# A change to a kernel

A Trainium2 kernel in raw Bass. Each change is traced through the code before it is run; then its result is given, and at the end why.

## The inputs

From the reference program:

~~~python
D_MODEL = 1024
BATCH = 1
SEQ = 512
DEPTH = 1
D_MIX = D_MODEL
D_S5 = D_MIX // 2
S5_GROUP = 16
N_S5_GROUPS = D_S5 // S5_GROUP
S5_STATE = 64
D_GDN = D_MIX - D_S5
GDN_HEAD_DIM = 128
N_GDN_HEADS = D_GDN // GDN_HEAD_DIM
CONV_WIDTH = 4
CHUNK = 64
D_IN = D_S5 + 4 * D_GDN + 2 * N_GDN_HEADS
N_EXPERT_GROUPS = 4
EXPERTS_PER_GROUP = 8
N_EXPERTS = N_EXPERT_GROUPS * EXPERTS_PER_GROUP
TOP_K_IN_GROUP = 2
D_EXPERT = D_MODEL // 4
N_MOD = 6
EPS = 1e-6
POOL_WIDTH = D_MODEL // 2
POOL_GROUPS = 4
POOL_GROUP_DIM = POOL_WIDTH // POOL_GROUPS
POOL_WINDOWS = (2, 4, 8, 16)
LRU_WIDTH = D_MODEL
LRU_HEADS = 16
LRU_HEAD_DIM = LRU_WIDTH // LRU_HEADS
RG_C = 8.0
IN_COLS = POOL_WIDTH + 2 * LRU_WIDTH + 2 * D_MODEL
N_GROUPS = 4
EXP_PER_GROUP = 4
N_EXP = N_GROUPS * EXP_PER_GROUP
TOP_K = 2
D_EXPERT_2 = D_MODEL // 2
_drawn_inputs = setup_inputs
def setup_inputs(seed=0):
    out = dict(first_inputs(seed))
    for name, value in second_inputs(seed + 1).items():
        if name != "x":
            out[name + "_2"] = value
    return out
def setup_inputs(seed=0):
    import zlib
    import numpy as np
    out = dict(_drawn_inputs(seed))
    spreads = {}
    factors = {'norm1_g': 4.548,
     'norm2_g': 3.514,
     'lam_re': 200.0,
     'lam_im': 3.611,
     'log_step': 3.437,
     's5_b_re': 6.56,
     's5_b_im': 21.31,
     's5_c_re': 4.607,
     's5_c_im': 21.588,
     'w_glu': 4.769,
     'b_glu': 55.818,
     'gdn_norm_g': 5.109,
     'norm1_g_2': 3.65,
     'pool_scale_2': 4.949,
     'conv_b_2': 2.999,
     'rg_b_r_2': 32.185,
     'rg_b_i_2': 8.0,
     'norm2_g_2': 2.743,
     'router_group_b_2': 5.149,
     'router_expert_b_2': 24.968,
     'norm_f_g_2': 22.9}
    for name, (base, spread) in spreads.items():
        noise = np.random.default_rng([zlib.crc32(name.encode()), seed]).standard_normal(out[name].shape)
        drawn = base * np.exp(spread * noise) if base else spread * noise
        out[name] = jnp.asarray(drawn.astype(out[name].dtype))
    for name, factor in factors.items():
        out[name] = (out[name] * factor).astype(out[name].dtype)
    return out
~~~

## The kernel

This version passes the check below. Parts that the changes do not touch are left out, as marked.

~~~python
from contextlib import ExitStack
import concourse.bass as bass
from concourse import mybir
F32 = mybir.dt.float32
I32 = mybir.dt.int32
U32 = mybir.dt.uint32
ALU = mybir.AluOpType
ACT = mybir.ActivationFunctionType
AX = mybir.AxisListType
P = 128
T = 512
NT = T // P
D = 1024
KD = D // P
HALF = 512
# ... lines 16 to 18 left out
CH = 64
# ... lines 20 to 25 left out
COLS = [("c", 8), ("s5_d", 4), ("b_glu", 4), ("conv_w", 48), ("gdn_g", 1), ("lam_re", 16), ("lam_im", 16),
# ... lines 27 to 32 left out
ADA0, NADA = 0, 4
IN0, NIN = 4, 5
# ... lines 35 to 43 left out
RING = 4
SLOT = 4096
UNIT = 6144
NU = 6
# ... lines 48 to 51 left out
class Experts:
    def __init__(self, tag, NE, NG, EG, HV, F, runs, slots, early, later, router, bias, gu, dn, gate, x_rows, y_rows,
# ... lines 54 to 62 left out
        self.base = [P // 4 * tiles.index(x) for x in range(NE)]
# ... lines 64 to 67 left out
        rows = [tiles[4 * i:4 * i + 4] for i in range(self.NP)]
        self.units = [(x, v) for row in rows for x in dict.fromkeys(row) if x < F for v in range(HV)][0:NU]
        self.steps, self.last, self.ups, self.downs = [], [], [], []
# ... lines 71 to 75 left out
        self.last = [0] * len(self.units)
        for row in rows:
            width = width_of(row)
            for v in range(HV):
                pieces = []
                for x in dict.fromkeys(row):
                    n = self.units.index((x, v))
                    self.last[n] = len(self.steps)
                    first = 32 * row.index(x)
# ... lines 85 to 121 left out
        self.eng, self.sem, self.n = eng, sem, 0
# ... lines 123 to 126 left out
    def link(self, ins):
        self.eng.wait_ge(self.sem, self.mark(ins))
# ... lines 129 to 146 left out
def over(ap, k):
    return ap.unsqueeze(2).to_broadcast([ap.shape[0], ap.shape[1], k])
def rows_of(ap, k):
    return ap.unsqueeze(1).to_broadcast([ap.shape[0], k, ap.shape[1]])
class Stream:
    def __init__(self, m, src):
        self.m, self.src, self.stop = m, src, len(src)
    def load(self, sp, lo, hi):
        for n in range(lo, min(hi, self.stop)):
            s, dst = n % RING, self.m.ring[:, n % RING, :]
            if self.src[n] is None:
                continue
            if n >= RING:
                sp.wait_ge(self.m.w_free[s], self.frees(n - RING))
            src = self.src[n]
            if n in LATE:
# ... lines 163 to 168 stand in the diff
        return self.loads(n) // 16
    def wait(self, pe, n):
        pe.wait_ge(self.m.w_ready[n % RING], self.loads(n))
    def free(self, ins, n):
        ins.then_inc(self.m.w_free[n % RING], 1)
    def wait_used(self, eng, n):
        eng.wait_ge(self.m.w_free[n % RING], self.frees(n))
# ... lines 176 to 182 left out
def token_mixer(nc, m, d, s5, g):
    with ExitStack() as ctx:
        sem = lambda name: ctx.enter_context(nc.semaphore(f"s5_{name}"))
        buf = m.spare.rearrange("p (n t) -> p n t", n=4)
        by_time = lambda ap: ap.rearrange("p (j n) -> p n j", j=4)
        ps = m.mix_ps
# ... lines 189 to 191 left out
        to_rows, rows, bu, rotated, x_out, y_mm, gel, to_ch, ch = \
            (sem(n) for n in ("torows", "rows", "bu", "rot", "x", "ymm", "gel", "toch", "ch"))
# ... lines 194 to 204 left out
        sq, length = cos_at.rearrange("p (b n) -> p b n", b=4), cos_at[:, 0:HALF]
# ... lines 206 to 222 left out
        half = [slice(0, CH), slice(CH, P)]
# ... lines 224 to 228 left out
        sqd, ssum, rec, root, lens, normed = (sem(n) for n in ("sqd", "ssum", "rec", "root", "lens", "normed"))
        grows, scores, diff, dec, egr, qd, x1, xi_ps, xi_ev = \
            (sem(n) for n in ("grows", "scores", "diff", "dec", "egr", "qd", "x1", "xips", "xiev"))
        cmr, cx, w_ev, upd, done, zs = (sem(n) for n in ("cmr", "cx", "wev", "upd", "done", "zs"))
# ... lines 233 to 235 left out
        b_rows, g_cols = m.big[0:NADA, 0:HALF], m.big[0:KD, 1536:1664]
        part = m.big[:, 2560:3584].rearrange("p (r n) -> p r n", r=2)
        fold = m.big[:, 3840:3968]
        bin_t = m.big[:, 3968:6016].rearrange("p (i r c) -> p i r c", i=NS5, r=2)
        eye2, by_row = m.big[:, 6016:6080], m.big[:, 6080:6096].rearrange("p (q r) -> p q r", r=4)
        shift, scale = m.big[:, 6096:6104], m.big[:, 6104:6112]
# ... lines 242 to 248 left out
        c_bc = m.mods[:, 3584:3840].rearrange("p (k n) -> p k n", k=KD)
# ... lines 250 to 253 left out
        (STEP, XR, RHO1, TH, K, R, HS, SN, BRE, BIM, DEN, CR, CI, RHO, TURN, T3, T0, T1, T2, T4) = \
            (sc[:, n, :] for n in range(20))
        x_ps, tp = ps[:, 4:6, :], ps[:, 6:8, :]
# ... lines 257 to 264 stand in the diff
        mod_ev, scale2_r, rows_st, shift_in, gate_in = (sem(n) for n in ("modev", "scale2", "rowsst", "shin", "gatein"))
        of_pair = lambda ap: ap.rearrange("p (n h) -> p n h", h=G16)
        by_lag = lambda ap, lags: ap.rearrange("p i (k h) -> p i k h", k=lags)
        def product_of(eng, n):
            if n % 4 == 3:
                m.stream.wait_used(eng, IN0 + n // 4)
# ... lines 271 to 274 left out
        first_slot, second_slot = (m.ring[:, (IN0 + n) % RING, :] for n in (1, 2))
# ... lines 276 to 282 left out
        def block_of(q, a, b):
            w = m.ring[:, (IN0 + q) % RING, :].rearrange("p (k n) -> p k n", k=KD)
            return w[:, 4 * b:4 * b + 4, 2 * a * P:2 * (a + 1) * P]
        def multiplied(eng, q, what):
            if what == "p4":
                m.stream.wait_used(eng, IN0 + q)
# ... lines 289 to 292 left out
        def moved_out(eng, q, what):
            eng.wait_ge(rows, 4 + ((3, "p1"), (4, "p1"), (4, "p5")).index((q, what)) + 1)
        def summed(eng, q, what):
            names = [(3, n) for n in ("t1", "s1", "t2", "s2", "s4", "t4", "s3", "t3")] + [(4, n) for n in ("s1", "s2", "s4", "s3")]
            eng.wait_ge(perm_own, 16 + names.index((q, what)) + 1)
        with nc.Block() as block:
            @block.sync
            def _(sp):
# ... lines 301 to 307 stand in the diff
                m.stream.load(sp, IN0 + RING, LATE[0])
                m.stream.load(sp, LATE[2], LATE[2] + 1)
                multiplied(sp, 4, "p3")
                sp.wait_ge(conv, 12)
                m.stream.load(sp, LATE[1], LATE[1] + 1)
                m.stream.wait_used(sp, IN0 + 4)
                sp.wait_ge(done, 10)
                m.stream.load(sp, LATE[0], LATE[0] + 1)
                m.stream.load(sp, LATE[3], LATE[7])
                m.stream.load(sp, OUT0, OUT0 + 2)
                m.stream.load(sp, LATE[7], LATE[7] + 1)
# ... lines 319 to 329 left out
            def _(pool):
# ... lines 331 to 337 left out
                st.link(pool.memset(fold, 0.0))
                for g in range(4):
                    pool.memset(fold[32 * g:32 * g + 1, :], 1.0).then_inc(fold_ready, 1)
# ... lines 341 to 346 stand in the diff
                st.link(pool.memset(m.upto[:], 1.0))
                st.link(pool.affine_select(out=m.upto[:], in_=m.upto[:], compare_op=ALU.is_ge, fill=0.0, base=0,
# ... lines 349 to 353 left out
                for n in range(6):
# ... lines 355 to 357 left out
                    st.link(pool.memset(mk, 1.0))
                    st.link(pool.affine_select(out=v, in_=v, compare_op=ALU.is_ge, fill=0.0, base=0,
                                               pattern=[[-2 * b, P // (2 * b)], [0, 2 * b]], channel_multiplier=1))
# ... lines 361 to 374 stand in the diff
                    c = (8 - 4 * h + n % 4) * HALF
                    pool.dma_start(late_rows[h][g:g + 32, :], d["b_ada"][0, c:c + HALF].partition_broadcast(32)).then_inc(bias_in, 16)
# ... lines 377 to 384 left out
                m.stream.wait_used(pool, IN0 + 1)
                m.stream.wait(pool, IN0 + 3)
                pool.tensor_tensor(t1, b_of[0, 1], b_of[0, 0], ALU.subtract).then_inc(perm_own, 1)
                pool.tensor_tensor(*v_sums["s1"]).then_inc(perm_own, 1)
                summed(pool, 3, "t1")
                pool.tensor_tensor(t2, b_of[1, 1], t1, ALU.subtract).then_inc(perm_own, 1)
                m.stream.wait_used(pool, IN0 + 2)
                summed(pool, 3, "s1")
                pool.tensor_tensor(*v_sums["s2"]).then_inc(perm_own, 1)
                summed(pool, 3, "s2")
                pool.tensor_tensor(*v_sums["s4"]).then_inc(perm_own, 1)
                summed(pool, 3, "t2")
                pool.tensor_tensor(t4, b_of[1, 0], t2, ALU.subtract).then_inc(perm_own, 1)
                pool.tensor_tensor(*v_sums["s3"]).then_inc(perm_own, 1)
                pool.tensor_tensor(t3, b_of[1, 1], b_of[0, 1], ALU.subtract).then_inc(perm_own, 1)
                m.stream.wait(pool, IN0 + 4)
                multiplied(pool, 3, "p5")
                pool.tensor_tensor(*z_sums["s1"]).then_inc(perm_own, 1)
                multiplied(pool, 3, "p6")
                summed(pool, 4, "s1")
                pool.tensor_tensor(*z_sums["s2"]).then_inc(perm_own, 1)
                multiplied(pool, 3, "p3")
                summed(pool, 4, "s2")
                pool.tensor_tensor(*z_sums["s4"]).then_inc(perm_own, 1)
                pool.tensor_tensor(*z_sums["s3"]).then_inc(perm_own, 1)
# ... lines 410 to 422 left out
            def _(dve):
# ... lines 424 to 465 left out
                for k in range(KD):
                    dve.tensor_scalar(c_bc[:, k, :], m.ones[:, 0:32], c_act[:, k:k + 1], None, ALU.mult).then_inc(cb_done, 1)
# ... lines 468 to 508 left out
                dve.wait_ge(squared, NT)
                st.link(ts(ms[:], m.ss[:], 1.0 / D, EPS, ALU.mult, ALU.add))
                dve.reciprocal(ms[:], ms[:]).then_inc(inverse, 1)
# ... lines 512 to 530 left out
                def times_power(to, re, im, k, minus):
                    st.link(tt(to(0), re, over(pr(k), G16), ALU.mult))
                    st.link(tt(tb, im, over(pi(k), G16), ALU.mult))
                    st.link(tt(to(0), to(0), tb, ALU.subtract))
                    st.link(tt(to(1), re, over(pi(k), G16), ALU.mult))
                    st.link(tt(tb, im, over(pr(k), G16), ALU.mult))
                    if minus:
                        return stt(to(1), to(1), -1.0, tb, ALU.mult, ALU.subtract)
                    return tt(to(1), to(1), tb, ALU.add)
# ... lines 540 to 543 left out
                end.then_inc(bin_in, 1)
                dve.wait_ge(bin_in, 1)
                dve.wait_ge(skip_ps, 1)
# ... lines 547 to 556 stand in the diff
                    dve.tensor_scalar(m.a_t[:, k, :], m.a_t[:, k, :], scale[:, k:k + 1], shift[:, k:k + 1], ALU.mult, ALU.add)\
                       .then_inc(a_done, 1)
                st.link(dve.tensor_reduce(s5.fold8[:], m.ident[:].rearrange("p (a e) -> p e a", a=4)[:, 0:8, :], AX.X, ALU.add))
# ... lines 560 to 570 left out
                tt(v3(AD), gates[:, :, 0:4], rows_of(row_at(m.rows, "dt_bias"), NT), ALU.add).then_inc(gv, 1)
# ... lines 572 to 595 left out
                end.then_inc(taps_r, 1)
                dve.wait_ge(gc, 1)
                st.link(dve.tensor_copy(GC, ps[:, 5, 64:80]))
                tt(DT, ps[:, 5, 80:96], GC, ALU.subtract).then_inc(gcd, 1)
                st.link(dve.tensor_copy(s5.of_time.rearrange("p j (g h) -> p j g h", g=2),
                                        m.ident[:].rearrange("p (g j h) -> p j g h", g=2, j=4)))
                tt(m.level[:, :, 0:CH], m.level[:, :, 0:CH], m.level[:, :, CH:P], ALU.add).then_inc(lvc, 1)
                dve.wait_ge(lvc, 1)
                tt(upto_c, m.upto[:, 0:CH], m.upto[:, CH:P], ALU.add).then_inc(lvc, 1)
                tt(eye_c, m.ident[:, 0:CH], m.ident[:, CH:P], ALU.add).then_inc(lvc, 1)
                for r in range(2):
                    st.link(dve.memset(pairs(s5.x[:, r, :])[:, :, 0], 0.0))
                def c11(q):
                    (to, moved), _ = ([r[:, :, h] for h in half_t] for r in rows_at[q])
                    moved_out(dve, q, "p1")
                    multiplied(dve, q, "p2")
                    tt(to, moved, both_p(1), ALU.add).then_inc(x_out, 1)
                def u2(q):
                    (_, moved), (to, _) = ([r[:, :, h] for h in half_t] for r in rows_at[q])
                    multiplied(dve, q, "p6")
                    tt(to, moved, both_p(3), ALU.add).then_inc(x_out, 1)
                def u4(q):
                    (_, to), (sums, p5) = ([r[:, :, h] for h in half_t] for r in rows_at[q])
# ... lines 619 to 624 left out
                    tt(to, sums, p5, ALU.add).then_inc(x_out, 1)
                def c12(q):
                    (_, to), _ = ([r[:, :, h] for h in half_t] for r in rows_at[q])
                    multiplied(dve, q, "p3")
                    added_up(dve, q, "u4")
                    tt(to, to, both_p(0), ALU.add).then_inc(x_out, 1)
                def u3(q):
                    _, (to, _) = ([r[:, :, h] for h in half_t] for r in rows_at[q])
                    multiplied(dve, q, "p7")
                    tt(to, to, both_p(1), ALU.add).then_inc(x_out, 1)
                def c22(q):
                    _, (sums, to) = ([r[:, :, h] for h in half_t] for r in rows_at[q])
                    added_up(dve, q, "u3")
                    tt(to, sums, both_p(2) if q == 3 else to, ALU.add).then_inc(x_out, 1)
                def c21(q):
# ... lines 640 to 642 left out
                    tt(to, to, both_p(3 if q == 3 else 0), ALU.add).then_inc(x_out, 1)
# ... lines 644 to 651 left out
                def bounded(t):
                    rows = h4(ps[:, 4 + 3 * (t % 2), :])
# ... lines 654 to 677 left out
                def update(i):
# ... lines 679 to 681 left out
                    if lv < 5:
                        both = xx[:, t].rearrange("p x h n -> p (x h n)")
                        tt(both, both, b, ALU.subtract).then_inc(done, 1)
# ... lines 685 to 825 left out
            def _(act):
# ... lines 827 to 843 left out
                def silu(n):
                    act.wait_ge(conv, n + 1)
                    to, o = (channels(n), channels(n, tap_sum(n))) if n < 8 else (tap_sum(n), tap_sum(n))
                    act.activation(to, o, ACT.Silu).then_inc(sil, 1)
# ... lines 848 to 853 left out
                def length_of(n):
                    if n >= 4:
                        act.wait_ge(ssum, n - 3)
                    act.activation(channels(n, sq[:, n % 4, :]), channels(n), ACT.Square).then_inc(sqd, 1)
                def block_out(q, what):
                    bank, home, h = (0, 0, 1) if what == "p1" else (2, 1, 1)
                    multiplied(act, q, what)
                    act.activation(rows_at[q][home][:, :, half_t[h]], both_p(bank), ACT.Copy).then_inc(rows, 1)
# ... lines 862 to 867 left out
                def tokens_out(t):
# ... lines 869 to 871 left out
                    for h in range(NH):
                        n, c = slice(h * P, (h + 1) * P), 4 * t + h
                        act.activation(k_tail[:, t, n], ps[:, 7, n], ACT.Copy, scale=EKT[:, c:c + 1]).then_inc(vk_ev, 1)
# ... lines 875 to 881 left out
                act.dma_start(b_rows, d["b_ada"].rearrange("o (n c) -> (o n) c", c=HALF)[0:NADA]).then_inc(rows_ready, 16)
                act.dma_start(m.rows[:], d["rows"].partition_broadcast(P)).then_inc(rows_ready, 16)
                act.dma_start(g_cols, d["norm1_g"].rearrange("(k n) -> k n", n=P)).then_inc(rows_ready, 16)
# ... lines 885 to 892 left out
                own.link(act.activation(s5.half_pi[:], m.ones[:, 0:1], ACT.Copy, scale=TWO_PI / 4))
# ... lines 894 to 897 left out
                def scaled_in(t):
                    if t >= 2:
                        act.wait_ge(turned, 2 * t - 2)
                    act.activation(x_n[:, t % 2, :], m.x[:, t, :], ACT.Copy, scale=rstd[:, t:t + 1]).then_inc(scaled, 1)
                def turned_out(t):
                    for h in range(2):
                        act.wait_ge(turned, 2 * t + h + 1)
                        act.activation(m.a_t[:, 4 * h:4 * h + 4, t * P:(t + 1) * P],
                                       x_ps[:, h, :].rearrange("p (k n) -> p k n", k=4), ACT.Copy).then_inc(a_out, 1)
                def part_out(n):
                    m.stream.wait_used(act, ADA0 + n)
                    if n >= 2:
                        act.wait_ge(folded, n - 1)
                    act.activation(part[:, n % 2, :], ps[:, n % 2, :], ACT.Copy).then_inc(ev, 1)
                act.wait_ge(m.x_in, 16)
                for t in range(NT):
                    if t:
                        act.wait_ge(squared, t)
                    act.activation(squares_of_x, m.x[:, t, :], ACT.Square, accum_out=m.ss[:, t:t + 1]).then_inc(squared, 1)
                act.wait_ge(inverse, 1)
                act.activation(rstd[:], ms[:], ACT.Sqrt).then_inc(rooted, 1)
                part_out(0)
                act.wait_ge(rooted, 1)
                scaled_in(0)
                scaled_in(1)
                turned_out(0)
                scaled_in(2)
# ... lines 925 to 932 stand in the diff
                act.wait_ge(gm, 1)
                act.activation(partial, ps[:, 3, :], ACT.Copy).then_inc(gp, 1)
# ... lines 935 to 942 left out
                own.link(act.activation(NAB, NAB, ACT.Exp, scale=-1.0))
                own.link(act.activation(SP, NAB, ACT.Ln, bias=1.0))
                act.activation(EA[:, 0:NH], row_at(m.rows, "a_log"), ACT.Exp).then_inc(ga, 1)
                channels_out(1)
                act.wait_ge(angle, 1)
                own.link(act.activation(s5.sin, s5.cos, ACT.Sin, scale=TWO_PI))
                own.link(act.activation(s5.cos, s5.cos, ACT.Abs))
                act.activation(s5.cos, s5.cos, ACT.Sin, scale=-TWO_PI, bias=s5.half_pi[:]).then_inc(waves, 1)
# ... lines 951 to 992 left out
                act.activation(length, length, ACT.Sqrt).then_inc(root, 1)
# ... lines 994 to 1038 left out
                for c in range(8):
                    t, s = c // 2, half[1 - c % 2]
# ... lines 1041 to 1058 left out
            def _(pe):
                def bank_free(n):
                    if n >= 4:
                        pe.wait_ge(conv, n - 3)
                    else:
                        pe.wait_ge(copied, n + 1)
# ... lines 1065 to 1077 stand in the diff
                        m.stream.free(last, c)
                    else:
                        last.then_inc(mm, 1)
# ... lines 1081 to 1086 left out
                def p1(q):
                    m.stream.wait(pe, IN0 + q)
# ... lines 1089 to 1137 left out
                def inputs(q):
                    pe.wait_ge(rows, 4)
# ... lines 1140 to 1163 left out
                def turn_back(q):
# ... lines 1165 to 1167 left out
                    for j in range(4):
                        for i in range(4):
                            last = pe.matmul(back[32 * i:32 * i + 32, j * P:(j + 1) * P], s5.of_time[:, j, :], m.u_t[:, q, i * P:(i + 1) * P],
                                             start=True, stop=True)
                    last.then_inc(to_ch, 1)
                def chunk_ends():
                    pe.wait_ge(gv, 2)
                    pe.matmul(ps[:, 5, 64:80], m.upto[:], G, start=True, stop=True)
                    pe.matmul(ps[:, 5, 80:96], m.same[:], G, start=True, stop=True)
                    for a in range(2):
                        last = pe.matmul(ps[:, 5, 96 + 16 * a:112 + 16 * a], m.same[:, CH * a:CH * a + 1].to_broadcast([P, P]), G,
                                         start=True, stop=True)
                    last.then_inc(gc, 1)
                def add_squares(n):
# ... lines 1182 to 1185 left out
                    pe.matmul(ps[o, 4, :], m.strip[:, 31 - n // 4:63 - n // 4], sq[:, n % 4, :], start=(n < 4), stop=(n >= 4))\
                      .then_inc(ssum, 1)
                def spread(n):
                    o, c = slice(32 * (n % 4), 32 * (n % 4) + 32), 32 * (n % 4) + n // 4
                    pe.wait_ge(root, 1)
                    if n >= 4:
                        pe.wait_ge(normed, 4)
                    pe.matmul(ps[:, 4 + n % 4, :], m.ident[o, c:c + 1].to_broadcast([32, P]), length[o, :], start=True, stop=True)\
                      .then_inc(lens, 1)
                def score(t):
# ... lines 1196 to 1203 left out
                    for h in range(NH):
                        n, c = slice(h * P, (h + 1) * P), 4 * t + h
                        last = pe.matmul(ps[:, ba, n], G[:, c:c + 1].to_broadcast([P, P]), m.upto[:], start=True, stop=True)
# ... lines 1207 to 1226 left out
                def first(i):
# ... lines 1228 to 1234 left out
                    if lv > 1:
                        pe.wait_ge(done, i - 3)
# ... lines 1237 to 1241 left out
                def second(i):
                    lv, t = steps[i]
                    pe.wait_ge(w_ev, i + 1)
                    if i >= 3:
                        pe.wait_ge(done, i - 2)
# ... lines 1247 to 1265 left out
                def values(t):
# ... lines 1267 to 1270 left out
                    elif t == 1:
                        pe.wait_ge(done, 20)
# ... lines 1273 to 1284 left out
                def glu(lo, hi):
                    w = m.ring[:, GLU0 % RING, 0:2048].rearrange("p (k n) -> p k n", k=4)
                    for n in range(lo, hi):
                        q, k = n // 4, n % 4
                        if n == 0:
                            m.stream.wait(pe, GLU0)
# ... lines 1291 to 1315 left out
                def attend(c):
                    t, s, o = c // 2, half[c % 2], half[1 - c % 2]
# ... lines 1318 to 1335 left out
                def mixed(q, lo, hi):
                    if lo == 4:
                        m.stream.wait(pe, OUT0 + q)
                        pe.wait_ge(o_q, 6 + q)
                        pe.wait_ge(fin, 2)
                    w = m.ring[:, (OUT0 + q) % RING, :].rearrange("p (k n) -> p k n", k=KD)
                    for k in range(lo, hi):
                        if k < 4:
                            pe.wait_ge(yout, k + 1)
                        pe.matmul(ps[:, 2 + q, :], m.y_t[:, k, 0:P], w[:, k, :], start=(k == 4), stop=(k == 3))
# ... lines 1346 to 1356 stand in the diff
                    for j in range(4):
                        last = pe.matmul(tp[:, 0, 0:NS5], s5.perm[:, j, :], m.big[:, 6080:6096], start=(j == 0), stop=(j == 3))
                    last.then_inc(skip_ps, 1)
                def turn_bin(b):
                    pe.wait_ge(bin_in, 1)
                    pe.wait_ge(skip_out, 1)
                    if b >= 2:
                        pe.wait_ge(bin_out, b - 1)
                    for i in range(4 * b, 4 * b + 4):
                        for r in range(2):
                            for g in range(2):
                                s, o = slice(CH * g, CH * g + CH), CH * (2 * (i % 4) + r)
                                last = pe.matmul(tp[s, b % 2, o:o + CH], bin_t[s, i, r, :], m.ident[s, s], start=True, stop=True)
                    last.then_inc(bin_turned, 1)
# ... lines 1371 to 1379 left out
                def turn(t):
                    pe.wait_ge(scaled, t + 1)
                    for h in range(2):
                        if t:
                            pe.wait_ge(a_out, 2 * t - 1 + h)
                        for k in range(4):
                            c = 4 * h + k
# ... lines 1387 to 1403 stand in the diff
                    m.stream.wait(pe, LATE[i])
                    if i == 0:
# ... lines 1406 to 1408 left out
                    w = m.ring[:, LATE[i] % RING, :].rearrange("p (c k n) -> p c k n", c=4, k=2)
                    for k in range(2):
                        for c in range(4):
                            o = slice(32 * c, 32 * c + 32)
                            last = pe.matmul(late_bank[h][o, :], c_bc[:, 2 * j + k, :], w[:, c, k, :],
                                             start=(j == 0 and k == 0), stop=(j == 3 and k == 1))
                    m.stream.free(last, LATE[i])
                def warm_up(n):
                    pe.wait_ge(const, 2)
                    pe.wait_ge(par, 16)
                    for _ in range(n):
                        pe.matmul(ps[:, 2, :], m.ident[:], m.par[:, KD:KD + HALF], start=True, stop=True)
                def unread(*widths):
                    for n in widths:
                        pe.matmul(ps[:, 2, 0:n], m.ident[:], m.x[:, 0, 0:n], start=True, stop=True)
# ... lines 1424 to 1433 left out
                    last.then_inc(gf, 1)
                warm_up(7)
# ... lines 1436 to 1460 stand in the diff
                product(1)
                taps_of(0)
# ... lines 1463 to 1563 left out
def load_up(sp, m, c, n, job):
# ... lines 1565 to 1567 left out
    src = c.gu[job] if isinstance(job, int) else c.gu[bass.ds(job, 1)].rearrange("o p n -> (o p) n")
# ... lines 1569 to 1572 left out
def load_down(sp, m, c, n, job):
# ... lines 1574 to 1576 left out
    src = c.dn[job] if isinstance(job, int) else c.dn[bass.ds(job, 1)].rearrange("o p n -> (o p) n")
# ... lines 1578 to 1582 left out
    for n, part in parts:
# ... lines 1584 to 1588 left out
def mix_and_route(nc, m, c, chunk0, gate, scale, shift, g_src, mixer, ctx, x):
    NE, NG, EG, F, NR, NP = c.NE, c.NG, c.EG, c.F, c.NR, c.NP
    NL, NS = NG + NE, NP + EXTRA
    sem = lambda name: ctx.enter_context(nc.semaphore(f"{c.tag}r_{name}"))
    sb = lambda name, shape, dt=F32: ctx.enter_context(nc.sbuf_tensor(f"{c.tag}r_{name}", shape, dt))
    ps = x.ps
    mm, sc, ev, kept, sq, inv, root = (sem(n) for n in ("mm", "sc", "ev", "kept", "sq", "inv", "root"))
    a_ready, tr, ev_a, ev_v, flat_lg, lg_out, logit, g_in = \
        (sem(n) for n in ("a", "tr", "eva", "evv", "lt", "lo", "lg", "gin"))
# ... lines 1598 to 1600 left out
        (sem(n) for n in ("ready", "both", "cnt", "small", "spread", "rank", "hot", "tab", "own", "ex", "wide", "ord"))
    first_hot, half = sem("fhot"), sem("half")
    x.kept = kept
    a_done, chosen, own_t = x.exps, x.chosen, sem("ownt")
# ... lines 1605 to 1608 left out
    if g_src is not None:
        scale = m.mods[:, 4 * D:5 * D]
# ... lines 1611 to 1618 left out
    fold = slots[:].rearrange("p t e -> p (t e)")[:, 0:NL]
    gpen = sb("gpen", [P, NT, NG])
    w_lg = at(m.par, c.router).rearrange("p (k n) -> p k n", k=KD)
    cols = m.route_cols
# ... lines 1623 to 1626 left out
    (GMAX, GI, PSUM_, V1, I1, V2, I2, E2, R, DV) = (one[:, n, :] for n in range(10))
# ... lines 1628 to 1632 left out
    first = list(dict.fromkeys(who for who, _ in c.units[0:NU] if c.base[who] < P))
# ... lines 1634 to 1675 left out
        for ap, pat, base, chan in ((iot[:], [[1, 32]], 0, 0), (iot_m[:], [[1, 32]], -64, 0),
                                    (row_of[:].rearrange("p (q a b) -> p q a b", q=4, a=8), [[32, 4], [1, 8], [8, 4]], 0, 0),
                                    (ids[:], [[P, NT], [T, 2]], -8192, 1), (e_col[:], [[0, 1]], 0, 1),
                                    (steps4[:], [[P, 4]], 0, 0)):
# ... lines 1680 to 1842 left out
    def vector(dve):
        st = Steps(dve, own)
        tt, ts, stt, red = dve.tensor_tensor, dve.tensor_scalar, dve.scalar_tensor_tensor, dve.tensor_reduce
# ... lines 1846 to 1872 left out
        def turned(t):
# ... lines 1874 to 1998 left out
        st = Steps(dve, own_t)
        ts, stt = dve.tensor_scalar, dve.scalar_tensor_tensor
# ... lines 2001 to 2010 left out
def gather(pool, m, c, i):
    to = m.y_t[:].rearrange("p k n -> p (k n)").rearrange("p (b n) -> p b n", b=4)[:, i % 2, :]
    pool.indirect_dma_start(to, None, c.x_rows, bass.IndirectOffsetOnAxis(c.token[:, i:i + 1], 0), bounds_check=T - 1,
                            oob_is_err=False).then_inc(c.got[i % 2], 16)
def experts(nc, m, c, tail_of, ctx, x):
    HV, NP, NJ = c.HV, c.NP, len(c.steps)
    sem = lambda name: ctx.enter_context(nc.semaphore(f"{c.tag}x_{name}"))
    sb = lambda name, shape, dt=F32: ctx.enter_context(nc.sbuf_tensor(f"{c.tag}x_{name}", shape, dt))
# ... lines 2019 to 2022 left out
    hs, h, ht, ps, tr, xa, xd = x.hs, x.h, x.ht, x.ps, x.tr, x.xa, x.xd
    ovf, in_x = sb("ovf", [1, 1 + EXTRA]), sb("in_x", [1, 2, c.NE])
    sl, hr, htr, hte, ya, yd, own, listed, complete = \
        (sem(n) for n in ("sl", "hr", "htr", "hte", "ya", "yd", "own", "lst", "complete"))
# ... lines 2027 to 2089 left out
    def tensor(pe):
        def turn(i):
            pe.wait_ge(c.got[i % 2], 16 * ((i + 1) // 2))
            pe.wait_ge(xa, i)
            pe.wait_ge(xd, i)
            for k in range(KD):
                last = pe.transpose(ps[:, k // 4, (k % 4) * P:(k % 4 + 1) * P], xg[:, i % 2, k * P:(k + 1) * P], m.ident[:])
            last.then_inc(tr, 1)
# ... lines 2098 to 2195 left out
    def vector(dve):
        st = Steps(dve, own)
        tt, ts, stt, red = dve.tensor_tensor, dve.tensor_scalar, dve.scalar_tensor_tensor, dve.tensor_reduce
        (PSUM_, E2, R) = (c.one[:, n, :] for n in (2, 7, 8))
# ... lines 2200 to 2216 left out
        def picks(l):
            slot, first = x.weight[:, 2], float((NP - L) * P)
# ... lines 2219 to 2267 left out
def overflow(nc, m, c, x, ctx):
    sem = lambda name: ctx.enter_context(nc.semaphore(f"{c.tag}o_{name}"))
    sb = lambda name, shape, dt=F32: ctx.enter_context(nc.sbuf_tensor(f"{c.tag}o_{name}", shape, dt))
    HV, NP, NJ = c.HV, c.NP, len(c.steps)
    wg = m.units[:, 3, 0:SLOT].rearrange("p (k n) -> p k n", k=KD)
    wd = m.units[:, 3, SLOT:UNIT].rearrange("p (k n) -> p k n", k=2)
    xg, ysb, xt, hs, h, ht, ps = m.units[:, 2, 0:D], m.units[:, 2, D:2 * D], x.xt, x.hs, x.h, x.ht, x.ps
    idx, to, dest = sb("idx", [P, 1], U32), sb("to", [P, 1], U32), sb("dest", [P, 2], U32)
    got = c.got_over
    stored = c.stored_over
    clean, wr, wr2, idx_r, tr, xe, up, sl, hr, htr, hte, down, ye = \
        (sem(n) for n in ("clean", "wr", "wr2", "idx", "tr", "xe", "up", "sl", "hr", "htr", "hte", "dn", "ye"))
# ... lines 2280 to 2282 left out
    def tiles(eng, body, before, behind=None):
# ... lines 2284 to 2291 left out
    def sync(sp):
# ... lines 2293 to 2308 left out
        def behind():
            rows = c.y_rows.rearrange("(k t p) n -> t p k n", k=2, t=NT)
# ... lines 2311 to 2393 left out
    def vector(dve):
# ... lines 2395 to 2397 left out
        def body(i):
# ... lines 2399 to 2401 left out
            if c.gate is not None:
                dve.wait_ge(down, i * HV + HV)
                for q in range(2):
                    cols = slice(q * HALF, (q + 1) * HALF)
# ... lines 2406 to 2419 left out
def load_rows(sp, c, y):
    rows = c.y_rows.rearrange("(k t p) n -> t p k n", k=2, t=NT)
# ... lines 2422 to 2429 left out
def last_rows(pe, c, x, sem):
    first = c.NP - c.KEPT
    def add(t, q, l):
        half = slice(q * HALF, (q + 1) * HALF)
# ... lines 2434 to 2458 left out
def combine_and_store(nc, m, c, x, ctx, d):
    sem = lambda name: ctx.enter_context(nc.semaphore(f"{c.tag}c_{name}"))
# ... lines 2461 to 2465 left out
    g_in, done, own, sq, inv, root, scaled, fin_a, fin_v, stored, most, last = \
        (sem(n) for n in ("g", "done", "own", "sq", "inv", "root", "z", "fina", "finv", "stored", "most", "last"))
# ... lines 2468 to 2502 left out
    def vector(dve):
        st = chain
        stt, ts, tt = dve.scalar_tensor_tensor, dve.tensor_scalar, dve.tensor_tensor
        def scale(t, q):
# ... lines 2507 to 2533 left out
def second_mixer(m, d):
# ... lines 2535 to 2544 left out
    cols = lambda ap, k: {(a, b): ap[:, a * k:(a + 1) * k, 1 - b, :] for a in range(2) for b in range(2)}
    first = offset_of("b_re")
# ... lines 2547 to 2551 left out
def combine_and_project(nc, m, c, x, ctx, d, s):
    N = NIN2 * 4
    sem = lambda name: ctx.enter_context(nc.semaphore(f"p2_{name}"))
    sb = lambda name, shape: ctx.enter_context(nc.sbuf_tensor(f"p2_{name}", shape, F32))
    pz, ps = x.ps[:, 0:4, :], x.ps[:, 4:8, :]
# ... lines 2557 to 2564 left out
    g_in, added, scaled, sq_x, sq_z, inv, root, a_ready, tr, ev, fin = \
        (sem(n) for n in ("g", "add", "z", "sqx", "sqz", "inv", "root", "a", "tr", "ev", "fin"))
    part = lambda n: m.mods[:, n * T:(n + 1) * T]
# ... lines 2568 to 2571 left out
    own, pown, sums_r, conv, gmm, ra, aa, sq, mu_r, mu_q, pin, pmm, pev, ca, cv, cnt_r, xdone = \
        (sem(n) for n in ("own", "pown", "sums", "conv", "gmm", "ra", "aa", "sq", "mur", "muq", "pin", "pmm",
                          "pev", "ca", "cv", "cnt", "xd"))
# ... lines 2575 to 2648 left out
    def tensor(pe):
        def turn(t):
            pe.wait_ge(a_ready, t + 1)
            for k in range(KD):
                last = pe.transpose(x.ps[:, 2 * t + k // 4, (k % 4) * P:(k % 4 + 1) * P], y[t][:, 1, k * P:(k + 1) * P], m.ident[:])
            last.then_inc(tr, 1)
# ... lines 2655 to 2663 left out
        def gates_of(q):
# ... lines 2665 to 2667 left out
            for k in range(2):
                for h in range(2):
                    rows, to = head[h], head[h if k == 0 else 1 - h]
# ... lines 2671 to 2679 left out
        def part(bank, left, right):
# ... lines 2681 to 2753 left out
    def scalar(act):
        st = Steps(act, sq)
# ... lines 2756 to 2767 left out
        def turned(t):
# ... lines 2769 to 2852 left out
    def gpsimd(pool):
        st = Steps(pool, pown)
# ... lines 2855 to 2878 left out
        def average(g):
# ... lines 2880 to 2882 left out
            src, dst = w2, w3
            for k in range(g + 1):
# ... lines 2885 to 2887 left out
                src, dst = dst, src
# ... lines 2889 to 2918 left out
    def vector(dve):
        st = Steps(dve, own)
        tt, ts, stt = dve.tensor_tensor, dve.tensor_scalar, dve.scalar_tensor_tensor
        def scale(t):
# ... lines 2923 to 3040 left out
class Merge:
    def __init__(self, m, c, s, sem, ps, a0, a1):
        self.m, self.s, self.ps = m, s, ps
        self.mm, self.added, self.moved, self.weights, self.done, self.own = \
# ... lines 3045 to 3065 left out
    def block(self, w, u, a, b):
        ap = self.m.ring[:, self.chunk(w, u) % RING, :]
        n, k = (D, 2) if w == "a" else (HALF, 4)
        first = (HALF * u if w == "a" else 0) + 2 * P * a
# ... lines 3070 to 3085 left out
    def part(self, pe, w, u, bank, left, right):
# ... lines 3087 to 3118 left out
        last = self.part(pe, w, u, 3, self.block(w, u, 1, 1), t[4])
# ... lines 3120 to 3156 left out
    def vector(self, dve):
        st = Steps(dve, self.own)
# ... lines 3159 to 3168 left out
        def gated(w, u, r, n):
            rows = self.sums[w, u][r][:, :, n]
# ... lines 3171 to 3216 left out
        sem = lambda name: ctx.enter_context(nc.semaphore(f"{c.tag}_{name}"))
# ... lines 3218 to 3224 left out
        x.ps = m.mix_ps if gate is not None else ctx.enter_context(nc.psum_tensor(f"{c.tag}_ps", [P, 8, HALF], F32))
        x.tr, x.xa, x.xd, x.chosen, x.order_r, x.exps = (sem(n) for n in ("tr", "xa", "xd", "tok", "ord", "ad"))
# ... lines 3227 to 3252 left out
def program(nc, d):
    with ExitStack() as ctx:
        sb = lambda name, shape, dt=F32: ctx.enter_context(nc.sbuf_tensor(name, shape, dt))
        sem = lambda name: ctx.enter_context(nc.semaphore(name))
# ... lines 3257 to 3259 left out
        d["y_rows"] = nc.dram_tensor("y_rows", (2 * T, D), F32, kind="Internal").ap()
# ... lines 3261 to 3265 left out
        m.ring = m.store[:, 0:RING * SLOT].rearrange("p (s n) -> p s n", s=RING)
# ... lines 3267 to 3269 left out
        m.rows = sb("rows", [P, NROW])
        m.ident, m.ones, m.tri = sb("ident", [P, P]), sb("ones", [P, P]), sb("tri", [P, P])
        masks = sb("masks", [P, D])
# ... lines 3273 to 3277 left out
        m.w_ready = [sem(f"w_ready{n}") for n in range(RING)]
        m.w_free = [sem(f"w_free{n}") for n in range(RING)]
# ... lines 3280 to 3283 left out
        with nc.semaphore("first_of_phases") as first:
# ... lines 3285 to 3288 left out
        src = [d["w_ada"][n] for n in range(NADA)] + [d["w_in"][n] for n in range(NIN)] + late[0:4] + [d["w_glu"]] + late[4:8]
# ... lines 3290 to 3293 left out
        m.stream = Stream(m, src)
# ... lines 3295 to 3344 left out
def _layouts(i):
# ... lines 3346 to 3358 left out
    cols = dict(
# ... lines 3360 to 3369 left out
    half = lambda w: w.reshape(16, D, 2, 256).transpose(0, 2, 1, 3).reshape(32, D, 256)
    dn = lambda w: f(w.reshape(32, 2, P, D).transpose(0, 2, 1, 3).reshape(32, P, 2 * D))
    heads = lambda w: w.reshape(8, P, 64).transpose(1, 0, 2).reshape(P, -1)
    return dict(
        x=f(i["x"][0].reshape(NT, P, D).transpose(1, 0, 2)),
        cols=f(np.concatenate([cols[n].reshape(P, k) for n, k in COLS], 1)),
        rows=f(np.concatenate([i["a_log"][0], i["dt_bias"][0], i["router_group_b_2"][0], i["router_expert_b_2"][0]])),
# ... lines 3377 to 3397 left out
~~~

## The check

Each version is built for the chip and then run in the instruction-level simulator with its race detector on. The run must end, and the outputs must be finite and agree with the reference within bounds. A version can fail by a data race, a semaphore race, a deadlock, NaN or inf, wrong values, a read of memory that it has not written, or a refusal by the build. The simulator fills memory that was never written with NaN and refuses most reads of bytes that still belong to an earlier tile.

## Change 1, to the kernel above

~~~diff
--- before.py
+++ after.py
@@ -163,6 +163,12 @@
                 sp.dma_start(dst.rearrange("p (c n) -> p c n", c=4), src).then_inc(self.m.w_ready[s], 16)
             else:
                 sp.dma_start(dst[:, 0:src.shape[1]], src).then_inc(self.m.w_ready[s], 16)
+    def load_halves(self, sp, n, first):
+        s, half = n % RING, SLOT // 2
+        if n >= RING:
+            sp.wait_ge(self.m.w_free[s], self.frees(n - RING))
+        sp.dma_start(self.m.ring[:, s, 0:half], self.src[n][:, 0:half]).then_inc(first, 16)
+        sp.dma_start(self.m.ring[:, s, half:], self.src[n][:, half:]).then_inc(self.m.w_ready[s], 16)
     def loads(self, n):
         return 16 * sum(1 for k in range(n % RING, n + 1, RING) if self.src[k] is not None)
     def frees(self, n):
@@ -257,8 +263,9 @@
         par, const, c_done, cb_done, fold_ready = sem("par"), sem("const"), sem("cact"), sem("cbc"), sem("fold")
         ev, pool_own, rows_ready, c_in = sem("ev"), sem("pool"), sem("rowsin"), sem("cin")
         lam_a, lam_v = sem("lama"), sem("lamv")
-        folded, squared, inverse, rooted, scaled, columns, scale_in, turned, a_out, a_done = \
-            (sem(f"n1_{n}") for n in ("folded", "sq", "inv", "root", "scaled", "cols", "scale", "tr", "out", "done"))
+        folded, squared, inverse, rooted, scaled, scale_in, turned, a_out, a_done = \
+            (sem(f"n1_{n}") for n in ("folded", "sq", "inv", "root", "scaled", "scale", "tr", "out", "done"))
+        ada_half, in_half = sem("ada_half"), sem("in_half")
         skip_in, skip_ps, skip_out, bin_in, bin_turned, bin_out, taps_in, taps_ps, taps_r, perm_own, padded = \
             (sem(n) for n in ("skipin", "skip", "skipout", "bin", "bturn", "bout", "tin", "tps", "tapsr", "perm", "pad"))
         bias_in, g_in, mod_st, mods_in = m.late_sems
@@ -301,7 +308,10 @@
                 sp.dma_start(m.par[:, 0:KD], d["cols"][:, 0:KD]).then_inc(c_in, 16)
                 sp.dma_start(m.par[:, KD:], d["cols"][:, KD:]).then_inc(par, 16)
                 sp.dma_start(m.x[:], d["x"]).then_inc(m.x_in, 16)
-                m.stream.load(sp, ADA0, IN0 + RING)
+                m.stream.load(sp, ADA0, ADA0 + 3)
+                m.stream.load_halves(sp, ADA0 + 3, ada_half)
+                m.stream.load_halves(sp, IN0, in_half)
+                m.stream.load(sp, IN0 + 1, IN0 + RING)
                 sp.wait_ge(m.x_in, 16)
                 for k in range(2):
                     sp.dma_start(d["y_rows"][k * T:(k + 1) * T].rearrange("(t p) n -> p t n", p=P), m.x[:]).then_inc(finite, 16)
@@ -341,6 +351,14 @@
                     pool.wait_ge(fold_ready, g + 1)
                 pool.iota(m.t_row[:], [[1, T]], base=0, channel_multiplier=0,
                           allow_small_or_imprecise_dtypes=True).then_inc(const, 1)
+                st.link(pool.memset(s5.perm, 0.0))
+                for r in range(4):
+                    rows = slice(32 * r, 32 * r + 32)
+                    for j in range(4):
+                        to = s5.perm[rows, j, :].rearrange("p (g j h) -> p g j h", g=2, j=4)[:, :, j, :]
+                        pool.tensor_copy(to, m.ident[rows, 32 * r:32 * r + 32].rearrange("p (g h) -> p g h", g=2))\
+                            .then_inc(perm_own, 1)
+                pool.wait_ge(perm_own, 16)
                 st.link(pool.memset(m.tri[:], 1.0))
                 st.link(pool.affine_select(out=m.tri[:], in_=m.tri[:], compare_op=ALU.is_gt, fill=0.0, base=0,
                                            pattern=[[1, P]], channel_multiplier=-1))
@@ -361,14 +379,6 @@
                     st.link(pool.affine_select(out=v, in_=v, compare_op=ALU.is_gt, fill=0.0, base=b,
                                                pattern=[[2 * b, P // (2 * b)], [0, 2 * b]], channel_multiplier=-1))
                     st.link(pool.memset(v[:, :, 0:b], 0.0))
-                st.link(pool.memset(s5.perm, 0.0))
-                for r in range(4):
-                    rows = slice(32 * r, 32 * r + 32)
-                    for j in range(4):
-                        to = s5.perm[rows, j, :].rearrange("p (g j h) -> p g j h", g=2, j=4)[:, :, j, :]
-                        pool.tensor_copy(to, m.ident[rows, 32 * r:32 * r + 32].rearrange("p (g h) -> p g h", g=2))\
-                            .then_inc(perm_own, 1)
-                pool.wait_ge(perm_own, 16)
                 pool.wait_ge(gm, 1)
                 for n in range(8):
                     h, g = n // 4, 32 * (n % 4)
@@ -547,10 +557,11 @@
                 dve.tensor_copy(skip[:], tp[:, 0, 0:NS5]).then_inc(skip_out, 1)
                 for r in range(2):
                     st.link(dve.tensor_copy(by_lag(b_rep[:, :, r, :], 4), bb[r].unsqueeze(2).to_broadcast([P, NS5, 4, G16])))
-                dve.wait_ge(columns, 1)
-                st.link(dve.tensor_copy(shift, ps[:, 3, 0:8]))
-                st.link(dve.tensor_copy(scale, ps[:, 3, 16:24]))
-                stt(scale, ps[:, 3, 8:16], 1.0, scale, ALU.add, ALU.mult).then_inc(scale_in, 1)
+                dve.wait_ge(folded, 2)
+                st.link(dve.tensor_copy(shift, ps[:, 2, 0:8]))
+                st.link(dve.tensor_copy(scale, ps[:, 2, 8:16]))
+                dve.wait_ge(folded, 4)
+                stt(scale, ps[:, 3, 0:8], 1.0, scale, ALU.add, ALU.mult).then_inc(scale_in, 1)
                 dve.wait_ge(a_out, 2 * NT)
                 dve.wait_ge(scale_in, 1)
                 for k in range(KD):
@@ -925,8 +936,8 @@
                 part_out(1)
                 turned_out(1)
                 scaled_in(3)
+                turned_out(2)
                 part_out(2)
-                turned_out(2)
                 turned_out(3)
                 part_out(3)
                 bin_copy(0)
@@ -1065,13 +1076,17 @@
                 def product(n):
                     c, j = IN0 + n // 4, n % 4
                     w = m.ring[:, c % RING, :].rearrange("p (k n) -> p k n", k=KD)
-                    if j == 0:
+                    if n == 0:
+                        pe.wait_ge(in_half, 16)
+                    elif j == 0:
                         m.stream.wait(pe, c)
                     if n >= 4:
                         bank_free(n - 4)
                     for k in range(KD):
                         if n == 0:
                             pe.wait_ge(a_done, k + 1)
+                            if k == 4:
+                                m.stream.wait(pe, c)
                         last = pe.matmul(ps[:, n % 4, :], w[:, k, j * P:(j + 1) * P], m.a_t[:, k, :],
                                          start=(k == 0), stop=(k == KD - 1))
                     if j == 3:
@@ -1346,11 +1361,11 @@
                 def columns_of(n):
                     pe.wait_ge(ev, n + 1)
                     for j in range(4):
-                        last = pe.matmul(ps[:, 3, 4 * n + j:4 * n + j + 1], part[:, n % 2, j * P:(j + 1) * P], fold[:, 0:1],
+                        last = pe.matmul(ps[:, 2 + n // 2, 4 * (n % 2) + j:4 * (n % 2) + j + 1], part[:, n % 2, j * P:(j + 1) * P], fold[:, 0:1],
                                          start=True, stop=True)
                     last.then_inc(folded, 1)
-                    if n == 3:
-                        pe.matmul(ps[:, 3, 16:24], g_cols, m.ident[0:KD, 0:KD], start=True, stop=True).then_inc(columns, 1)
+                def gain_columns():
+                    pe.matmul(ps[:, 2, 8:16], g_cols, m.ident[0:KD, 0:KD], start=True, stop=True)
                 def skip_rows():
                     pe.wait_ge(perm_own, 16)
                     pe.wait_ge(skip_in, 1)
@@ -1387,17 +1402,25 @@
                             last = pe.transpose(x_ps[:, h, k * P:(k + 1) * P], x_n[:, t % 2, c * P:(c + 1) * P], m.ident[:])
                         last.then_inc(turned, 1)
                 def modulation(n):
-                    m.stream.wait(pe, ADA0 + n)
+                    if n < 3:
+                        m.stream.wait(pe, ADA0 + n)
+                    else:
+                        pe.wait_ge(ada_half, 16)
                     if n >= 2:
                         pe.wait_ge(ev, n - 1)
                     w = m.ring[:, n % RING, :].rearrange("p (k n) -> p k n", k=KD)
-                    for k in range(KD):
-                        g = slice(32 * (k % 4), 32 * (k % 4) + 32)
-                        last = pe.matmul(ps[g, n % 2, :], c_bc[:, k, :], w[:, k, :], start=(k < 4), stop=False)
+                    for k in range(4):
+                        g = slice(32 * k, 32 * k + 32)
+                        pe.matmul(ps[g, n % 2, :], c_bc[:, k, :], w[:, k, :], start=True, stop=False)
                     for a4 in range(4):
                         g, cols = slice(32 * a4, 32 * a4 + 32), slice(a4 * P, (a4 + 1) * P)
-                        last = pe.matmul(ps[g, n % 2, cols], m.ident[0:NADA, n:n + 1].to_broadcast([NADA, 32]), b_rows[:, cols],
-                                         start=False, stop=True)
+                        pe.matmul(ps[g, n % 2, cols], m.ident[0:NADA, n:n + 1].to_broadcast([NADA, 32]), b_rows[:, cols],
+                                  start=False, stop=False)
+                    if n == 3:
+                        m.stream.wait(pe, ADA0 + 3)
+                    for k in range(4, KD):
+                        g = slice(32 * (k - 4), 32 * (k - 4) + 32)
+                        last = pe.matmul(ps[g, n % 2, :], c_bc[:, k, :], w[:, k, :], start=False, stop=True)
                     m.stream.free(last, ADA0 + n)
                 def late_part(i):
                     h, j = i // 4, i % 4
@@ -1436,25 +1459,25 @@
                 pe.wait_ge(cb_done, KD)
                 pe.wait_ge(rows_ready, 48)
                 pe.wait_ge(fold_ready, 4)
+                gain_columns()
+                skip_rows()
                 modulation(0)
-                skip_rows()
+                warm_up(1)
                 columns_of(0)
                 turn(0)
                 modulation(1)
                 turn(1)
                 columns_of(1)
+                turn(2)
                 modulation(2)
-                turn(2)
+                turn(3)
                 columns_of(2)
-                turn(3)
                 modulation(3)
-                unread(3 * P)
+                turn_bin(0)
                 columns_of(3)
-                unread(2 * P)
-                turn_bin(0)
+                turn_bin(1)
                 product(0)
                 gate_sums()
-                turn_bin(1)
                 turn_bin(2)
                 gate_columns()
                 turn_bin(3)
~~~

### Trace

1. The hunks in order:
- `load_halves` splits one chunk DMA in two: `first` and `w_ready[s]` each get 16.
- The semaphore `columns` goes; `ada_half` and `in_half` come.
- SP loads chunks 3 and 4 by halves, and 0-2 and 5-7 whole.
- Pool builds `s5.perm` before the masks; the later copy is removed.
- DVE waits `folded` 2, reads bank 2 columns 0:8 and 8:16, then waits `folded` 4 and reads bank 3 columns 0:8.
- ACT swaps `turned_out(2)` and `part_out(2)`.
- `product(0)` waits `in_half`, then `w_ready` at k = 4.
- `columns_of` writes bank `2 + n // 2`; `gain_columns` writes bank 2, columns 8:16.
- `modulation` places the bias between the k halves, and chunk 3 is gated by halves.
- The PE call order changes: `gain_columns` and `skip_rows` come first, `warm_up(1)` follows `modulation(0)`, the `unread` calls go, and `turn_bin` moves earlier.

2. Are the split loads counted and gated correctly? For n = 3, s = 3, and `loads(3)` = 16. Only the second half increments `w_ready[3]`, so its 16 means the second half landed; `ada_half` 16 means the first landed. PE waits `ada_half` before k = 0..3 and `m.stream.wait(pe, ADA0 + 3)` before k = 4..7. The ring view is `(k n)` with n = 512, so columns 0:2048 are exactly k = 0..3. Each semaphore has one DMA in flight and is waited at full count, as the Trainium skill's DMA page requires.

3. Chunk 4 goes to slot 0 after `sp.wait_ge(self.m.w_free[s], self.frees(n - RING))`, so both halves follow the last read of chunk 0. `product(0)` waits `in_half` 16, reads k = 0..3, then waits `w_ready[0]` = 32 at k = 4. Products 1 to 3 follow on PE with both waits passed. SP then loads 5, 6 and 7, each behind its own free. Order on SP is still 0..7.

4. Is `s5.perm` sound at its new place? The memset is linked, 4 x 4 copies give `perm_own` 16, and `pool.wait_ge(perm_own, 16)` follows. Later sums wait 16 + index + 1, so the base is unchanged. The copies read `m.ident`, whose builder lies in lines left out, as does the storage of `s5.perm`; the printed lines raise no conflict.

5. Does `modulation` still accumulate? For n = 0, k = 0..3 each start quadrant k of bank 0. Each bias matmul adds 128 columns in its own quadrant with `start=False`, and k = 4..7 add in quadrants 0..3. The PSUM page says the clear is per bank and quadrant, so no start erases another quadrant. The same terms are summed, and `last` is the k = 7 matmul, which PE finishes last. For n = 3, bank 1 is reused after `ev` >= 2, thus after `part_out(1)`. This closes.

6. Can the reordering deadlock? `turn(2)` needs `a_out` 3 and 4 from `turned_out(1)` and `scaled` 3; both are issued earlier on ACT. `turn(3)` needs `a_out` 5 and 6 from `turned_out(2)`, which now precedes `part_out(2)` and needs only `turned` 6 from `turn(2)`. `part_out(2)` needs `folded` 1 and chunk 2 freed; `columns_of(2)` then needs `ev` 3. `part_out(3)` needs `folded` 2, and `modulation(3)` needs `ev` 2. `turn_bin(0)` and `turn_bin(1)` need `bin_in` and `skip_out`; DVE issues both before its `folded` waits, and `skip_ps` comes from the early `skip_rows`. The producer of `skip_in` is left out. No cycle appears.

7. Are the new PSUM reads clear of PE? DVE reads bank 2 after `folded` 2. After `columns_of(1)`, PE touches banks 4 and 5, 0, 3, 1, then 6 and 7; `product(0)` in bank 0 waits `a_done`, which follows both DVE reads. The DVE read of bank 3 waits for `folded` 4, all four `columns_of` being issued. With `unread` gone from this stretch, nothing writes bank 2 beside the DVE read. No collision is found.

8. Who owns bank 2 columns 8:16 when DVE reads them? The writer is `pe.matmul(ps[:, 2, 8:16], g_cols, m.ident[0:KD, 0:KD], start=True, stop=True)`, called right after the opening waits. `rows_ready` 48 covers `g_cols`. The first `warm_up(7)` also writes bank 2, but earlier, so it is harmless.

9. The following PE sequence is `skip_rows()` (bank 6), `modulation(0)` (bank 0), `warm_up(1)`, `columns_of(0)`. The body of `warm_up` is `pe.matmul(ps[:, 2, :], m.ident[:], m.par[:, KD:KD + HALF], start=True, stop=True)`. Its output is all 512 columns and all 128 partitions of bank 2, so it includes 8:16. With `start=True` it overwrites rather than adds, and PE matmuls complete in program order. Does anything rewrite 8:16 afterwards? `columns_of(0)` writes 0:4 and `columns_of(1)` writes 4:8; `columns_of(2)` and `(3)` write bank 3. `gain_columns` is called once. Was the gain copied out before? DVE copies it only after `folded` 2, later than `warm_up(1)`. Nothing restores it.

10. The value read is therefore identity times `par[:, 8 + 8 : 8 + 16]`, that is par columns 16:24. By `COLS`, c has 8, s5_d 4 and b_glu 4, so columns 16:24 are the first eight of `conv_w`. `scale` becomes (1 + modulation) times convolution taps, where `norm1_g`, enlarged by 4.548, belongs. The numbers are finite. They multiply every row of `m.a_t`, which feeds all `product(n)` of the first mixer. The shift columns 0:8 are written after the warm-up and stay right. No race report is due, as both writes are on PE and the DVE read is ordered after them.

11. Weighing: chunk halves, bank ownership between engines and wait order hold on the printed lines. The overwrite of the gain columns occurs on every schedule and makes the normalised input wrong by large, channel-dependent factors. The forecast is finite but wrong outputs, with the hidden position of the `m.ident` builder a lesser uncertainty.

Verdict before the run: it gives wrong values (chance of passing: 3 in 100).

### Result

The version failed with a data race.

~~~text
RaceCondition: Single-core race (core 0)
READ(masks) without proper synchronization with prior op WRITE(masks) which is Pool instruction #37, but this READ is only synchronized with Pool instructions through #33.
Prior Instruction I-160 :  PL TensorScalarAffineSelect wait:S[s5_pool]>=8 out=[dt.float32@masks_set:[[1024, 128], [1, 128]]] in=[R[Pool_zero], dt.float32@masks_set:[[1024, 128], [1, 128]]] base=0 pattern=[[1, 128]] channel_multiplier=-1 compare_op=AluOpType.is_ge fill_value=nan  update:S[s5_pool]++1
Current Instruction I-1920 :  PE Matmult wait:S[s5_gv]>=2 out=[dt.float32@mix_ps_set+2624:[[4096, 128], [1, 16]]] in=[dt.float32@dr_col_set+48:[[176, 128], [1, 16]], dt.float32@masks_set:[[1024, 128], [1, 128]]] start_tensor_calc=True stop_tensor_calc=True tile_size=(128, 128) tile_position=(0, 0) 
~~~

## Trying a fix

PE's read, `m.upto` in `chunk_ends` behind `s5_gv` >= 2, is ordered only through Pool #33. The unfinished write is Pool #37, the `affine_select` of `m.upto`. Before the change, `skip_rows` waiting `perm_own` 16 also covered the masks. Moving the `s5.perm` block ahead of them ends that: #33 is likely its last copy, followed by two writes of `m.tri` (#34, #35) and two of `m.upto` (#36, #37). PE needs a signal behind the last mask. `fold_ready` can carry a fifth count, ordered after its four; awaited before `product(0)`, it also covers later mask readers that depend on PE, such as DVE behind `gc`. Step 9's overwrite of the gain is mended too: `gain_columns` goes below `warm_up(1)`.

~~~diff
--- before.py
+++ after.py
@@ -380,4 +380,5 @@
                                                pattern=[[2 * b, P // (2 * b)], [0, 2 * b]], channel_multiplier=-1))
                     st.link(pool.memset(v[:, :, 0:b], 0.0))
+                pool.memset(v[:, :, 0:b], 0.0).then_inc(fold_ready, 1)
                 pool.wait_ge(gm, 1)
                 for n in range(8):
@@ -1460,8 +1461,8 @@
                 pe.wait_ge(rows_ready, 48)
                 pe.wait_ge(fold_ready, 4)
-                gain_columns()
                 skip_rows()
                 modulation(0)
                 warm_up(1)
+                gain_columns()
                 columns_of(0)
                 turn(0)
@@ -1477,4 +1478,5 @@
                 columns_of(3)
                 turn_bin(1)
+                pe.wait_ge(fold_ready, 5)
                 product(0)
                 gate_sums()
~~~

The repeated memset stores the same zeros after Pool has waited for its linked mask writes, so count 5 publishes the masks. Pool raises it before waiting for `gm`, so PE's wait should close no cycle. The gain now lands after the warm-up and before `folded` 2. No semaphore is added. What remains is a left-out reader that used the old order without passing through PE, or a left-out use of `fold_ready`. Chance of passing: 83 in 100.

The patched version passed the check.

The run confirms the three edits together; it does not test the gain move alone, and the patched version was not run on a chip. The patch cures the race: `fold_ready` 5 follows the last linked mask write. It repeats one memset, and its wait, before `product(0)` rather than in `chunk_ends`, also holds back products that read no mask. The call of `chunk_ends` and most of the mask readers are in lines left out; that the wait precedes them rests on the clean run. The early `s5.perm` block and the split loads stay.

## Why change 1 failed

The deciding rule is in the message: a read must be synchronized with the prior write. The Trainium skill's architecture overview says that engines meet only through semaphores and that unsynced access is a real hazard, so a chip could read an unfinished mask if Pool fell behind. DVE had its cover through `skip_ps`, behind the same PE wait. For the gain, a PE write with `start=True` replaces what an earlier matmul left in the columns that it covers.

The trace in hindsight. Step 4 went wrong. It checked only Pool's own count: "The memset is linked, 4 x 4 copies give `perm_own` 16", and asked about `m.ident` and storage. It assumed that moving a signal earlier leaves its waiters as they were. Its "the printed lines raise no conflict" is false: `skip_rows` waits for `perm_own` 16, which the change raises before the masks are written, and `chunk_ends` waits only for `gv` before it reads `m.upto`. Step 11's "wait order hold" is false for the same reason.

Steps 9 and 10 name a second fault that the code supports. Its columns recount correctly to the first eight of `conv_w`. The numerical effect was not seen, since the race was reported first. The patched version does not have it, because it calls `gain_columns()` after `warm_up(1)`.

To carry over. When a block that raises a semaphore moves ahead of other writes on its engine, list every write the old wait also covered, and find for each later cross-engine reader, here PE and DVE reading the masks, another wait, either its own or one that reaches it through another engine.
